# A change to a kernel

A Trainium2 kernel in Tile. Each change is traced through the code before it is run; then its result is given, and at the end why.

## The inputs

From the reference program:

~~~python
D_MODEL = 1024
BATCH = 1
SEQ = 256
DEPTH = 1
A_HEADS = 8
A_HEAD_DIM = 64
A_WIDTH = A_HEADS * A_HEAD_DIM
MOBA_BLOCK = 256
MOBA_TOPK = 3
MOBA_Q_CHUNK = 32
B_HEADS = 8
B_NOPE = 64
B_ROPE = 32
B_V = 64
B_WIDTH = B_HEADS * B_V
Q_LORA = 256
KV_LORA = 128
MLA_Q_BLOCK = 128
PEER_HEADS = 8
PEER_NKEYS = 128
PEER_EXPERTS = PEER_NKEYS * PEER_NKEYS
PEER_HALF = 128
PEER_QDIM = 2 * PEER_HALF
PEER_TOPK = 16
PEER_TOKEN_CHUNK = 128
ROPE_THETA = 10000.0
RMS_EPS = 1e-6
IN_WIDTHS = (A_WIDTH, A_WIDTH, A_WIDTH, Q_LORA, KV_LORA, B_ROPE, D_MODEL, D_MODEL)
IN_TOTAL = 3 * A_WIDTH + Q_LORA + KV_LORA + B_ROPE + 2 * D_MODEL
kernel_name = "hybrid_moba_mla_peer_block"
_drawn_inputs = setup_inputs
def setup_inputs(seed: int = 0) -> dict:
    key = jax.random.key(seed)
    ks = jax.random.split(key, 20)
    f32 = jnp.float32
    L = DEPTH
    def nrm(k, shape, scale):
        return jax.random.normal(k, shape, f32) * scale
    def gain(k, shape):
        return 1.0 + 0.02 * jax.random.normal(k, shape, f32)
    x = jax.random.normal(ks[0], (BATCH, SEQ, D_MODEL), f32)
    positions = jnp.broadcast_to(jnp.arange(SEQ, dtype=jnp.int32), (BATCH, SEQ))
    return {
        "x": x,
        "positions": positions,
        "mix_norm_g": gain(ks[1], (L, D_MODEL)),
        "w_in": nrm(ks[2], (L, D_MODEL, IN_TOTAL), D_MODEL ** -0.5),
        "q_norm_g": gain(ks[3], (L, Q_LORA)),
        "w_q_up": nrm(ks[4], (L, Q_LORA, B_HEADS * (B_NOPE + B_ROPE)), Q_LORA ** -0.5),
        "kv_norm_g": gain(ks[5], (L, KV_LORA)),
        "w_kv_up": nrm(ks[6], (L, KV_LORA, B_HEADS * (B_NOPE + B_V)), KV_LORA ** -0.5),
        "w_branch_a": nrm(ks[7], (L, A_WIDTH, D_MODEL), A_WIDTH ** -0.5),
        "w_branch_b": nrm(ks[8], (L, B_WIDTH, D_MODEL), B_WIDTH ** -0.5),
        "w_out": nrm(ks[9], (L, D_MODEL, D_MODEL), D_MODEL ** -0.5),
        "ffn_norm_g": gain(ks[10], (L, D_MODEL)),
        "w_peer_query": nrm(ks[11], (L, D_MODEL, PEER_HEADS * PEER_QDIM), D_MODEL ** -0.5),
        "peer_sub_keys_1": nrm(ks[12], (L, PEER_HEADS, PEER_NKEYS, PEER_HALF), PEER_HALF ** -0.5),
        "peer_sub_keys_2": nrm(ks[13], (L, PEER_HEADS, PEER_NKEYS, PEER_HALF), PEER_HALF ** -0.5),
        "peer_expert_u": nrm(ks[14], (L, PEER_EXPERTS, D_MODEL), D_MODEL ** -0.5),
        "peer_expert_v": nrm(ks[15], (L, PEER_EXPERTS, D_MODEL), (PEER_HEADS * PEER_TOPK) ** -0.5),
        "final_norm_g": gain(ks[16], (D_MODEL,)),
    }
def setup_inputs(seed=0):
    import zlib
    import numpy as np
    out = dict(_drawn_inputs(seed))
    spreads = {}
    factors = {'mix_norm_g': 8.0,
     'q_norm_g': 8.0,
     'kv_norm_g': 8.0,
     'ffn_norm_g': 45.906,
     'final_norm_g': 8.203}
    for name, (base, spread) in spreads.items():
        noise = np.random.default_rng([zlib.crc32(name.encode()), seed]).standard_normal(out[name].shape)
        drawn = base * np.exp(spread * noise) if base else spread * noise
        out[name] = __import__('jax').numpy.asarray(drawn.astype(out[name].dtype))
    for name, factor in factors.items():
        out[name] = (out[name] * factor).astype(out[name].dtype)
    return out
~~~

## The kernel

This version passes the check below.

~~~python
import math
from contextlib import ExitStack
import ml_dtypes
import numpy as np
import concourse.bass as bass
import concourse.tile as tile
from concourse import mybir
from concourse._compat import with_exitstack
F32 = mybir.dt.float32
F32R = mybir.dt.float32r
BF = mybir.dt.bfloat16
U32 = mybir.dt.uint32
I32 = mybir.dt.int32
AF = mybir.ActivationFunctionType
OP = mybir.AluOpType
AX = mybir.AxisListType
P = 128
T = 256
NT = 2
D = 1024
ND = 8
H = 8
EPS = 1e-6
NEG = -1.0e30
NA = 7
NCAND = 16 + 8 * NA + 8
CHUNKS = (416, 512, 512, 512, 512, 512, 512, 512)
SCALE_A = 1.0 / math.sqrt(64)
SCALE_B = 1.0 / math.sqrt(96)
NZ = 8
NB = 2
NP = 10
C_ID, C_FREQ, C_W = 0, 128, 176
B_ID, B_MASK, B_I16, B_IOTA, B_W = 0, 128, 384, 640, 1664
@with_exitstack
def block_kernel(ctx, tc, consts, constb, pos, x, g_mix, g_ffn, g_fin, w_in, g_q, w_qup, g_kv, w_kvup,
                 w_ba, w_bb, w_out, w_pq, keys, exp_u, exp_v, out):
    nc = tc.nc
    V, S, G, PE = nc.vector, nc.scalar, nc.gpsimd, nc.tensor
    ctx.enter_context(tc.manual_schedule())
    per = ctx.enter_context(tc.tile_pool(name="per", bufs=1))
    wp = ctx.enter_context(tc.tile_pool(name="wp", bufs=4))
    ps = ctx.enter_context(tc.tile_pool(name="ps", bufs=1, space=bass.MemoryType.PSUM))
    dram = ctx.enter_context(tc.tile_pool(name="dram", bufs=1, space=bass.MemoryType.DRAM))
    def acc():
        return ps.tile([P, 512], F32, name="acc", tag="acc", bufs=4)
    def sct():
        return ps.tile([P, 512], F32, name="sc", tag="sc", bufs=2)
    def trt():
        return ps.tile([P, 512], F32, name="tr", tag="tr", bufs=2)
    units = []
    def add(ap, w):
        units.append((ap, w))
        return len(units) - 1
    def flat_units(t, off, n, w):
        return [add(t[:, off + u * w: off + (u + 1) * w], w) for u in range(n)]
    def chunk_units(c):
        return flat_units(w_in, sum(CHUNKS[:c]) * 8, 4, 2 * CHUNKS[c])
    U_C = {c: chunk_units(c) for c in range(3)}
    U_QUP = flat_units(w_qup, 0, 2, 768)
    U_KVUP = flat_units(w_kvup, 0, 1, 1024)
    for c in range(3, 8):
        U_C[c] = chunk_units(c)
    U_BA = [flat_units(w_ba, 2048 * hf, 2, 1024) for hf in range(2)]
    U_BB = [flat_units(w_bb, 2048 * hf, 2, 1024) for hf in range(2)]
    U_OUT = {}
    for dq in range(2):
        for hf in range(2):
            for u in range(2):
                k = 4 * hf + 2 * dq + u
                U_OUT[hf, 2 * dq + u] = add(w_out[:, 1024 * k:1024 * (k + 1)], 1024)
    U_Q, U_U, U_V = {}, {}, {}
    def add_q(h):
        for c in range(2 * h, 2 * h + 2):
            units.append((w_pq[c * P:(c + 1) * P, :], 1024))
            U_Q[c] = len(units) - 1
    def add_u(j):
        units.append((exp_u[j], 1024))
        U_U[j] = len(units) - 1
    for h in range(H):
        add_q(h)
    for j in range(P):
        add_u(j)
    for j in range(P):
        units.append((exp_v[:, j, :], 1024))
        U_V[j] = len(units) - 1
    lo_eng = {i: True for c in range(4, 8) for i in U_C[c]}
    lo_eng.update({i: True for hf in range(2) for i in U_BA[hf]})
    lo_eng.update({U_Q[i]: True for i in range(16)})
    lo_eng.update({U_U[j]: True for j in range(NP)})
    raw, split = {}, {}
    state = {"dma": 0, "split": 0, "end": len(units)}
    def emit_dma():
        i = state["dma"]
        if i >= state["end"]:
            return
        ap, w = units[i]
        raw[i] = wp.tile([P, 1024], F32, name="raw")
        nc.sync.dma_start(raw[i][:, :w], ap)
        state["dma"] += 1
    def emit_split(later=None):
        i = state["split"]
        if i >= state["end"]:
            return
        while state["dma"] <= min(i + 3, state["end"] - 1):
            emit_dma()
        ap, w = units[i]
        r = raw.pop(i)
        hi = wp.tile([P, 1024], F32R, name="hi")
        lo = wp.tile([P, 1024], F32R, name="lo")
        S.activation(hi[:, :w], r[:, :w], AF.Copy)
        e = G if lo_eng.get(i) else V
        def lower():
            e.tensor_tensor(lo[:, :w], r[:, :w], hi[:, :w].bitcast(F32), op=OP.subtract)
        if later is None:
            lower()
        else:
            later.append(lower)
        split[i] = (hi, lo)
        state["split"] += 1
    def wget(i, ahead=2):
        while state["split"] <= min(i + ahead, state["end"] - 1):
            emit_split()
        return split.pop(i)
    def mm3(o, sh, sl, mh, ml, start, stop):
        PE.matmul(o, sh, mh, start=start, stop=False)
        PE.matmul(o, sh, ml, start=False, stop=False)
        PE.matmul(o, sl, mh, start=False, stop=stop)
    ident = per.tile([P, P], F32, name="ident")
    c16 = per.tile([P, B_IOTA - B_I16], BF, name="c16")
    i16b = c16.rearrange("p (a k) -> p a k", a=16)
    iota = per.tile([P, P, NB], BF, name="iota")
    small = per.tile([P, 64], F32, name="small")
    nc.gpsimd.memset(small[:, 63:64], -0.5)
    h2 = per.tile([P, ND, 2, T], F32R, name="h2")
    h2h, h2l = h2[:, :, 0], h2[:, :, 1]
    x2d = dram.tile([T, D], F32, name="x2d")
    gd = dram.tile([P * P * P, 1], F32, name="gd")
    gld = dram.tile([P, P, P], F32, name="gld")
    p1 = ExitStack()
    pb = p1.enter_context(tc.tile_pool(name="pb", bufs=1))
    def n4(name):
        return pb.tile([P, 1024], F32, name=name, tag="n4", bufs=8)
    def t8(name):
        return pb.tile([P, 8, T], F32R, name=name, tag="t8", bufs=4)
    zero = pb.tile([P, 512], F32, name="zero")
    nc.gpsimd.memset(zero, 0.0)
    ones = pb.tile([P, P], F32, name="ones")
    nc.gpsimd.memset(ones, 1.0)
    xt = [n4("x0"), n4("x1")]
    gr, g0 = n4("gr"), n4("g0")
    V.memset(gr, 0.0)
    nc.scalar.dma_start(g0[0:1, :], g_mix)
    nc.scalar.dma_start(ident, consts[:, C_ID:C_ID + P])
    freq = pb.tile([P, 48], F32, name="freq")
    nc.scalar.dma_start(freq, consts[:, C_FREQ:C_FREQ + 48])
    for hf in range(2):
        cs = slice(hf * 512, (hf + 1) * 512)
        for t in range(NT):
            nc.sync.dma_start(xt[t][:, cs], x[t * P:(t + 1) * P, cs])
            if hf == 0:
                emit_dma()
    for _ in range(2):
        emit_dma()
    zb = zero.bitcast(BF)
    def idle(n):
        o = sct()
        for _ in range(n):
            PE.matmul(o, zb[:, :P], zb[:, :512], start=True, stop=True)
    idle(5)
    gbp = [acc(), acc()]
    def spread(hf):
        cs = slice(hf * 512, (hf + 1) * 512)
        PE.matmul(gbp[hf], ones, gr[:, cs], start=True, stop=True)
    V.tensor_copy(gr[0:1, :512], g0[0:1, :512])
    V.tensor_copy(gr[0:1, 512:], g0[0:1, 512:])
    spread(0)
    idle(2)
    posi = pb.tile([P, 16], I32, name="posi")[:, :NT]
    nc.gpsimd.dma_start(posi, pos)
    gqb = pb.tile([P, 384], F32, name="gqb")
    cb = pb.tile([P, B_I16], BF, name="cb")
    identb = cb[:, B_ID:B_ID + P]
    maskb = cb[:, B_MASK:B_MASK + 2 * P]
    def late_constants():
        nc.gpsimd.dma_start(c16, constb[:, B_I16:B_IOTA])
        nc.gpsimd.dma_start(cb, constb[:, :B_I16])
    tok = small[:, 44:45]
    tokw = pb.tile([P, P], F32, name="tokw")
    zq = [0]
    def clear_gates():
        if zq[0] < NZ:
            w = P * P // NZ
            dst = gd[zq[0] * P * w:(zq[0] + 1) * P * w, :].rearrange("(p a c) o -> p a (c o)", p=P, c=512)
            nc.scalar.dma_start(dst, zero[:, None, :].to_broadcast([P, w // 512, 512]))
            zq[0] += 1
    def rsqrt_mean(ss, n):
        G.tensor_scalar(ss, ss, 1.0 / n, EPS, op0=OP.mult, op1=OP.add)
        G.tensor_tensor(ss, ss, small[:, 63:64], op=OP.pow)
    def quad_T(src, dh, dl, t, b0, nb=4, scale=None, ps_=trt, diag=None):
        tr = ps_()
        for b in range(nb):
            bs = slice(b * P, (b + 1) * P)
            if diag is None:
                PE.transpose(tr[:, bs], src[:, bs], ident)
            else:
                PE.matmul(tr[:, bs], src[:, bs], diag, start=True, stop=True)
        tv = tr[:, :nb * P].rearrange("p (b n) -> p b n", b=nb)
        dst = (slice(None), slice(b0, b0 + nb), slice(t * P, (t + 1) * P))
        if scale is None:
            S.activation(dh[dst], tv, AF.Copy)
            V.tensor_tensor(dl[dst], tv, dh[dst].bitcast(F32), op=OP.subtract)
        else:
            S.activation(dh[dst], tv, AF.Copy, scale=scale)
            V.scalar_tensor_tensor(dl[dst], tv, scale, dh[dst].bitcast(F32), op0=OP.mult, op1=OP.subtract)
    hTh, hTl = t8("hTh"), t8("hTl")
    xg = [n4("xg") for _ in range(NT)]
    def gain_mul(t, hf):
        cs = slice(hf * 512, (hf + 1) * 512)
        V.tensor_tensor(xg[t][:, cs], xt[t][:, cs], gbp[hf], op=OP.mult)
    def x_T(t, hf):
        quad_T(xg[t][:, hf * 512:(hf + 1) * 512], hTh, hTl, t, 4 * hf)
    rs1 = [small[:, t:t + 1] for t in range(NT)]
    def row_scales():
        for t in range(NT):
            junk = n4("junk")
            S.activation(junk, xt[t], AF.Square, accum_out=rs1[t])
            rsqrt_mean(rs1[t], D)
    nstep = [0]
    def step(ids, u, nd, w, th, tl, tiles, before=None, ahead=2):
        nstep[0] += 1
        if nstep[0] > 4 and nstep[0] % 4 == 0:
            clear_gates()
        hi, lo = wget(ids[u], ahead)
        for low in range(2):
            for t in range(NT):
                if before and not low:
                    before(t)
                sl = slice(t * P, (t + 1) * P)
                o = tiles[t][:, :w]
                for k in range(2):
                    db, ws = 2 * u + k, slice(k * w, (k + 1) * w)
                    if low:
                        PE.matmul(o, th[:, db, sl], lo[:, ws], start=False, stop=db == nd - 1)
                    else:
                        PE.matmul(o, th[:, db, sl], hi[:, ws], start=db == 0, stop=False)
                        PE.matmul(o, tl[:, db, sl], hi[:, ws], start=False, stop=False)
    def chunk(c, between=()):
        tiles = [acc(), acc()]
        for u in range(4):
            step(U_C[c], u, ND, CHUNKS[c], hTh, hTl, tiles)
            if u < len(between):
                between[u]()
        return tiles
    def first_chunk():
        tiles = [acc(), acc()]
        gain_mul(0, 0)
        gain_mul(1, 0)
        later = []
        emit_split(later)
        x_T(0, 0)
        x_T(1, 0)
        spread(1)
        later.pop()()
        gain_mul(0, 1)
        emit_split()
        gain_mul(1, 1)
        step(U_C[0], 0, ND, CHUNKS[0], hTh, hTl, tiles, ahead=1)
        step(U_C[0], 1, ND, CHUNKS[0], hTh, hTl, tiles, ahead=0, before=lambda t: t and x_T(0, 1))
        emit_split()
        x_T(1, 1)
        step(U_C[0], 2, ND, CHUNKS[0], hTh, hTl, tiles, ahead=1)
        nc.sync.dma_start(gqb[:, :256], g_q.to_broadcast([P, 256]))
        nc.sync.dma_start(gqb[:, 256:], g_kv.to_broadcast([P, 128]))
        step(U_C[0], 3, ND, CHUNKS[0], hTh, hTl, tiles)
        row_scales()
        late_constants()
        emit_split()
        return tiles
    def rope(dst, src, cs, sn, nh, half):
        tc_ = pb.tile([P, 512], F32, name="rc", tag="rc", bufs=2)
        ts_ = pb.tile([P, 512], F32, name="rs", tag="rs", bufs=2)
        w = nh * 2 * half
        sh = [P, nh, 2, half]
        s4 = src.rearrange("p h (z f) -> p h z f", z=2)
        V.tensor_tensor(tc_[:, :w].rearrange("p (h z f) -> p h z f", h=nh, z=2), s4,
                        cs[:, None, None, :].to_broadcast(sh), op=OP.mult)
        V.tensor_tensor(ts_[:, :w].rearrange("p (h z f) -> p h z f", h=nh, z=2), s4,
                        sn[:, None, None, :].to_broadcast(sh), op=OP.mult)
        c3 = tc_[:, :w].rearrange("p (h z) -> p h z", h=nh)
        s3 = ts_[:, :w].rearrange("p (h z) -> p h z", h=nh)
        G.tensor_tensor(dst[:, :, :half], c3[:, :, :half], s3[:, :, half:], op=OP.subtract)
        G.tensor_tensor(dst[:, :, half:], c3[:, :, half:], s3[:, :, :half], op=OP.add)
    posf = pb.tile([P, 32], F32, name="posf")[:, :NT]
    G.tensor_copy(posf, posi)
    ang = pb.tile([P, NT, 48], F32, name="ang")
    kk = pb.tile([P, NT, 48], F32, name="kk")
    kc = pb.tile([P, NT, 48], F32, name="kc")
    arg = pb.tile([P, 2, NT, 48], F32, name="arg")
    trig = pb.tile([P, 2, NT, 48], F32, name="trig")
    trs = pb.tile([P, 2, NT, 32], F32, name="trs")
    def token_numbers():
        V.scalar_tensor_tensor(tokw.rearrange("p (a k) -> p a k", a=8), i16b[:, :8], 16.0,
                               i16b.rearrange("p k a -> p a k")[:, :8], op0=OP.mult, op1=OP.add)
        V.tensor_copy(iota, tokw[:, :, None].to_broadcast([P, P, NB]))
        V.tensor_tensor(tokw, ident, tokw, op=OP.mult)
        V.tensor_reduce(tok, tokw, AX.X, OP.add)
    def angles():
        for t in range(NT):
            G.tensor_scalar(ang[:, t], freq, posf[:, t:t + 1], None, op0=OP.mult)
        MAGIC = 1.5 * 2.0 ** 23
        C1 = 6.28125
        C2 = float(np.float32(np.round((2 * math.pi - C1) * 2 ** 20) / 2 ** 20))
        C3 = 2 * math.pi - C1 - C2
        for w in range(2):
            G.tensor_scalar(kk, ang, 1.0 / (2 * math.pi), 0.25 if w == 0 else 0.0, op0=OP.mult, op1=OP.add)
            G.tensor_scalar(kk, kk, MAGIC, None, op0=OP.add)
            G.tensor_scalar(kk, kk, MAGIC, None, op0=OP.subtract)
            a = arg[:, w]
            for c, prev in ((C1, ang), (C2, a), (C3, a)):
                G.tensor_scalar(kc, kk, -c, None, op0=OP.mult)
                G.tensor_tensor(a, kc, prev, op=OP.add)
            if w == 0:
                G.tensor_scalar(a, a, math.pi / 2, None, op0=OP.add)
            G.tensor_scalar(a, a, 3.1415925, -3.1415925, op0=OP.min, op1=OP.max)
    def sines():
        S.activation(trig, arg, AF.Sin)
        for t in range(NT):
            V.tensor_scalar(trs[:, :, t], trig[:, :, t, :32], rs1[t], None, op0=OP.mult)
    angles()
    lat = first_chunk()
    sines()
    cTh = pb.tile([P, 3, T], F32R, name="cTh")
    cTl = pb.tile([P, 3, T], F32R, name="cTl")
    kpe = pb.tile([P, NT, 32], F32, name="kpe")
    cn = [n4("cn"), n4("cn")]
    def latent_sums(t):
        c = cn[t]
        S.activation(c[:, :416], lat[t][:, :416], AF.Copy, scale=rs1[t])
        for k, (a, b) in enumerate(((0, 256), (256, 384))):
            ss = small[:, 4 + 2 * t + k:5 + 2 * t + k]
            S.activation(c[:, 512 + a:512 + b], c[:, a:b], AF.Square, accum_out=ss)
            rsqrt_mean(ss, b - a)
    def latent_norm(t):
        c = cn[t]
        for k, (a, b) in enumerate(((0, 256), (256, 384))):
            ss = small[:, 4 + 2 * t + k:5 + 2 * t + k]
            V.scalar_tensor_tensor(c[:, 512 + a:512 + b], c[:, a:b], ss, gqb[:, a:b], op0=OP.mult, op1=OP.mult)
        rope(kpe[:, t:t + 1, :], c[:, None, 384:416], trig[:, 0, t, 32:48], trig[:, 1, t, 32:48], 1, 16)
    for t in range(NT):
        latent_sums(t)
    qk_n = [n4("qk"), n4("qk")]
    qaT = pb.tile([P, 4, T], F32, name="qaT", tag="t4", bufs=4)
    kaT = pb.tile([P, 4, T], F32, name="kaT", tag="t4", bufs=4)
    def qa_evac(tiles, which):
        for t in range(NT):
            rope(qk_n[t][:, which * 512:(which + 1) * 512].rearrange("p (h z) -> p h z", h=H),
                 tiles[t].rearrange("p (h z) -> p h z", h=H), trs[:, 0, t], trs[:, 1, t], H, 32)
    def qa_T(which, dst):
        for t in range(NT):
            tr = trt()
            for b in range(4):
                PE.transpose(tr[:, b * P:(b + 1) * P],
                             qk_n[t][:, which * 512 + b * P:which * 512 + (b + 1) * P], ident)
            S.activation(dst[:, :, t * P:(t + 1) * P], tr.rearrange("p (b n) -> p b n", b=4), AF.Copy)
    qps = chunk(1, (lambda: latent_norm(0), lambda: latent_norm(1)))
    qa_evac(qps, 0)
    for t in range(NT):
        quad_T(cn[t][:, 512:], cTh, cTl, t, 0, nb=3)
    kps = chunk(2, (token_numbers,))
    qa_evac(kps, 1)
    qa_T(0, qaT)
    qb_n = [n4("qb"), n4("qb")]
    kb_n = [n4("kb"), n4("kb")]
    vb = [pb.tile([P, 512], F32, name="vb", tag="v", bufs=4) for _ in range(NT)]
    va = [pb.tile([P, 512], F32, name="va", tag="v", bufs=4) for _ in range(NT)]
    for hf in range(2):
        tiles = [acc(), acc()]
        hi, lo = wget(U_QUP[hf])
        for t in range(NT):
            sl = slice(t * P, (t + 1) * P)
            for b in range(2):
                bs = slice(b * 384, (b + 1) * 384)
                mm3(tiles[t][:, :384], cTh[:, b, sl], cTl[:, b, sl], hi[:, bs], lo[:, bs], b == 0, b == 1)
        for t in range(NT):
            src = tiles[t][:, :384].rearrange("p (h z) -> p h z", h=4)
            dst = qb_n[t][:, hf * 384:(hf + 1) * 384].rearrange("p (h z) -> p h z", h=4)
            S.activation(dst[:, :, :64], src[:, :, :64], AF.Copy)
            rope(dst[:, :, 64:], src[:, :, 64:], trig[:, 0, t, 32:48], trig[:, 1, t, 32:48], 4, 16)
    hi, lo = wget(U_KVUP[0])
    for hf in range(2):
        for t in range(NT):
            sl = slice(t * P, (t + 1) * P)
            kd = kb_n[t][:, :768].rearrange("p (h z) -> p h z", h=H)
            ku = acc()
            cs = slice(hf * 512, (hf + 1) * 512)
            mm3(ku, cTh[:, 2, sl], cTl[:, 2, sl], hi[:, cs], lo[:, cs], True, True)
            kv = ku.rearrange("p (h z) -> p h z", h=4)
            S.activation(kd[:, 4 * hf:4 * hf + 4, :64], kv[:, :, :64], AF.Copy)
            V.tensor_copy(vb[t][:, hf * 256:(hf + 1) * 256].rearrange("p (h z) -> p h z", h=4), kv[:, :, 64:])
            if hf == 0:
                G.tensor_copy(kd[:, :, 64:], kpe[:, t:t + 1, :].to_broadcast([P, H, 32]))
    vps = chunk(3)
    qa_T(1, kaT)
    for t in range(NT):
        S.activation(va[t], vps[t], AF.Copy, scale=rs1[t])
    qbT = t8("qbT")
    kbT = t8("kbT")
    def mla_T(src, dst, t, hf):
        tr = acc()
        for b in range(4):
            h = 4 * hf + b
            PE.transpose(tr[:96, b * P:(b + 1) * P], src[t][:, h * 96:(h + 1) * 96], ident)
        V.tensor_copy(dst.bitcast(F32)[:96, 4 * hf:4 * hf + 4, t * P:(t + 1) * P],
                      tr[:96].rearrange("p (b n) -> p b n", b=4))
    mla_steps = [(s, d, t, hf) for s, d in ((qb_n, qbT), (kb_n, kbT)) for t in range(NT) for hf in range(2)]
    ya = pb.tile([P, NT, 512], F32, name="ya", tag="y", bufs=2)
    yb = pb.tile([P, NT, 512], F32, name="yb", tag="y", bufs=2)
    heads = []
    for h in range(H):
        r = slice((h % 2) * 64, (h % 2) * 64 + 64)
        heads.append((qaT[r, h // 2, :], kaT[r, h // 2, :], va, h, SCALE_A, ya))
    for h in range(H):
        heads.append((qbT.bitcast(F32)[:96, h, :], kbT.bitcast(F32)[:96, h, :], vb, h, SCALE_B, yb))
    live = {}
    def att_a(i):
        q, k, v, h, sc, y = heads[i]
        s = sct()
        PE.matmul(s[:, :256], q[:, 128:], k, start=True, stop=False, skip_group_check=True)
        PE.matmul(s[:, 256:384], q[:, :128], k[:, :128], start=False, stop=False, skip_group_check=True)
        PE.matmul(s[:, 128:384], identb, maskb, start=False, stop=True, skip_group_check=True)
        st = pb.tile([P, 16], F32, name="st", tag="st", bufs=4)
        V.tensor_reduce(st[:, 0:1], s[:, 256:384], AX.X, OP.max)
        V.tensor_reduce(st[:, 1:2], s[:, :256], AX.X, OP.max)
        V.tensor_scalar(st[:, 2:4], st[:, 0:2], -sc, None, op0=OP.mult)
        p = pb.tile([P, 384], F32, name="p", tag="p", bufs=2)
        S.activation(p[:, :128], s[:, 256:384], AF.Exp, bias=st[:, 2:3], scale=sc, accum_out=st[:, 4:5])
        S.activation(p[:, 128:], s[:, :256], AF.Exp, bias=st[:, 3:4], scale=sc, accum_out=st[:, 5:6])
        live[i] = (p, st)
    def att_b(i):
        p, st = live[i]
        tr = trt()
        for b in range(3):
            PE.transpose(tr[:, b * P:(b + 1) * P], p[:, b * P:(b + 1) * P], ident)
        pt = pb.tile([P, 384], F32, name="pt", tag="pt", bufs=2)
        V.tensor_copy(pt, tr[:, :384])
        live[i] = (pt, st, tr)
    def att_c(i):
        q, k, v, h, sc, y = heads[i]
        pt, st, tr = live.pop(i)
        hs = slice(h * 64, (h + 1) * 64)
        PE.matmul(tr[:, 384:448], pt[:, :128], v[0][:, hs], start=True, stop=True)
        PE.matmul(tr[:, 448:512], pt[:, 128:256], v[0][:, hs], start=True, stop=False)
        PE.matmul(tr[:, 448:512], pt[:, 256:384], v[1][:, hs], start=False, stop=True)
        V.reciprocal(st[:, 6:8], st[:, 4:6])
        V.tensor_tensor(y[:, :, hs], tr[:, 384:512].rearrange("p (t z) -> p t z", t=2),
                        st[:, 6:8, None].to_broadcast([P, 2, 64]), op=OP.mult)
    tg = [[pb.tile([P, 1024], F32, name=f"tg{g}{t}") for t in range(NT)] for g in range(2)]
    rsh = small[:, 12:14]
    V.tensor_scalar(rsh, small[:, 0:2], 0.5, None, op0=OP.mult)
    yT = {}
    def y_T(y, g, t):
        if t == 0:
            yT[g] = [pb.tile([P, 4, T], F32R, name=f"yT{g}{k}", tag="t4", bufs=4) for k in range(2)]
        quad_T(y[:, t], yT[g][0], yT[g][1], t, 0, ps_=acc)
    def gate_gen(c):
        tiles = [acc(), acc()]
        for u in range(4):
            step(U_C[4 + c], u, ND, 512, hTh, hTl, tiles)
            if u == 3:
                for t in range(NT):
                    S.activation(tg[c // 2][t][:, (c % 2) * 512:(c % 2 + 1) * 512], tiles[t], AF.Tanh,
                                 scale=rsh[:, t:t + 1])
            yield
    def branch_gen(g, hf):
        tiles = [acc(), acc()]
        cs = slice(hf * 512, (hf + 1) * 512)
        for u in range(2):
            step((U_BA, U_BB)[g][hf], u, 4, 512, yT[g][0], yT[g][1], tiles)
            if u == 1:
                for t in range(NT):
                    V.scalar_tensor_tensor(tg[g][t][:, cs], tg[g][t][:, cs], 1.0, tiles[t], op0=OP.add, op1=OP.mult)
                    if g == 1:
                        V.tensor_tensor(tg[1][t][:, cs], tg[1][t][:, cs], tg[0][t][:, cs], op=OP.add)
            yield
    def fillers():
        for c in range(4):
            yield from gate_gen(c)
        for hf in range(2):
            yield from branch_gen(0, hf)
    fill = fillers()
    def filler():
        next(fill, None)
    NHD = 2 * H
    for i in range(NHD + 2):
        if i < NHD:
            att_a(i)
        if i < 8:
            mla_T(*mla_steps[i])
        filler()
        if 0 < i <= NHD:
            att_b(i - 1)
        if i > 1:
            att_c(i - 2)
        if i in (11, 12):
            y_T(ya, 0, i - 11)
    filler()
    for t in range(NT):
        y_T(yb, 1, t)
    filler()
    filler()
    mTh, mTl = t8("mTh"), t8("mTl")
    def merge_T(hf):
        for t in range(NT):
            quad_T(tg[1][t][:, hf * 512:(hf + 1) * 512], mTh, mTl, t, 4 * hf, scale=0.5)
    for _ in branch_gen(1, 0):
        pass
    bb1 = branch_gen(1, 1)
    next(bb1)
    merge_T(0)
    for _ in bb1:
        pass
    gb = n4("gb")
    nc.gpsimd.dma_start(gb, g_ffn.to_broadcast([P, D]))
    wo = [[acc(), acc()], [acc(), acc()]]
    for hf in range(2):
        for u in range(2):
            step({k: U_OUT[hf, k] for k in range(4)}, u, ND, 512, mTh, mTl, wo[hf])
            if (hf, u) == (0, 0):
                merge_T(1)
    x2 = [n4("x2") for _ in range(NT)]
    hg = [n4("hg") for _ in range(NT)]
    ss2 = small[:, 32:38]
    dg = [gqb[:, t * P:(t + 1) * P] for t in range(NT)]
    def residual(t, a, b, k, last_part=None):
        cs = slice(a, b)
        if last_part is None:
            V.tensor_tensor(x2[t][:, cs], wo[a // 512][t][:, a % 512:a % 512 + b - a], xt[t][:, cs], op=OP.add)
        else:
            V.tensor_tensor(x2[t][:, cs], x2[t][:, cs], last_part[:, :b - a], op=OP.add)
        S.activation(tg[0][t][:, cs], x2[t][:, cs], AF.Square, accum_out=ss2[:, 2 * k + t:2 * k + t + 1])
    def h2_gain(t, a, b):
        V.tensor_tensor(hg[t][:, a:b], x2[t][:, a:b], gb[:, a:b], op=OP.mult)
    def h2_T(t, hf, ps_=trt):
        quad_T(hg[t][:, hf * 512:(hf + 1) * 512], h2h, h2l, t, 4 * hf, ps_=ps_, diag=dg[t])
    wl = {(hf, u): wget(U_OUT[hf, 2 + u], 0) for hf in range(2) for u in range(2)}
    def out_mm(t, a, b, own=None):
        sl = slice(t * P, (t + 1) * P)
        hf, c0 = divmod(a, 512)
        for k in range(4):
            hi, lo = wl[hf, k // 2]
            cs = slice((k % 2) * 512 + c0, (k % 2) * 512 + c0 + b - a)
            o = wo[hf][t][:, c0:c0 + b - a] if own is None else own[:, :b - a]
            mm3(o, mTh[:, 4 + k, sl], mTl[:, 4 + k, sl], hi[:, cs], lo[:, cs], own is not None and k == 0, k == 3)
    def sq_sum(t, k, last=False):
        ss = ss2[:, t:t + 1]
        if k == 0:
            V.tensor_scalar(ss, ss, 1.0 / D, EPS, op0=OP.mult, op1=OP.add)
        else:
            V.scalar_tensor_tensor(ss, ss2[:, 2 * k + t:2 * k + t + 1], 1.0 / D, ss, op0=OP.mult, op1=OP.add)
        if last:
            G.tensor_tensor(ss, ss, small[:, 63:64], op=OP.pow)
            S.activation(dg[t], ident, AF.Copy, scale=ss)
    for hf in range(2):
        out_mm(0, 512 * hf, 512 * hf + 512)
        residual(0, 512 * hf, 512 * hf + 512, hf)
        h2_gain(0, 512 * hf, 512 * hf + 512)
        sq_sum(0, hf, hf == 1)
    lower = []
    emit_split(lower)
    out_mm(1, 0, 512)
    residual(1, 0, 512, 0)
    h2_gain(1, 0, 512)
    out_mm(1, 512, 768)
    residual(1, 512, 768, 1)
    V.tensor_tensor(x2[1][:, 768:], wo[1][1][:, 256:], xt[1][:, 768:], op=OP.add)
    sq_sum(1, 0)
    h2_gain(1, 512, 768)
    sq_sum(1, 1)
    own = sct()
    out_mm(1, 768, 1024, own)
    residual(1, 768, 1024, 2, own)
    h2_gain(1, 768, 1024)
    sq_sum(1, 2, True)
    lower.pop()()
    h2_T(0, 0, acc)
    h2_T(0, 1)
    idle(2)
    h2_T(1, 0)
    h2_T(1, 1, acc)
    for t in range(NT):
        nc.sync.dma_start(x2d[t * P:(t + 1) * P, :], x2[t])
    p1.close()
    mp = ctx.enter_context(tc.tile_pool(name="mp", bufs=1))
    gm = mp.tile([P, P, T], F32, name="gm")
    at = [0]
    def temp(cols):
        a = at[0]
        n = -(-cols // T)
        at[0] = a + n
        return gm[:, P - a - n:P - a, :].rearrange("p a b -> p (a b)")[:, :cols]
    HG = H // 2
    BT = [(t, g) for t in range(NT) for g in range(2)]
    def chk(ap):
        return ap.rearrange("p (c h k) -> p c h k", c=2, h=HG)
    kt = temp(2 * H * P).rearrange("p (c n) -> p c n", n=P)
    nc.sync.dma_start(kt, keys)
    mval = {b: chk(temp(P)) for b in BT}
    midx = {b: chk(temp(P).bitcast(U32)) for b in BT}
    cand = {b: temp(HG * NCAND).rearrange("p (h c) -> p h c", h=HG) for b in BT}
    bpos = {b: temp(HG * 16).bitcast(U32).rearrange("p (h k) -> p h k", h=HG) for b in BT}
    best = {b: temp(64).rearrange("p (h k) -> p h k", h=HG) for b in BT}
    dec = temp(6 * 64).rearrange("p (c k) -> p c k", c=6)
    oh = temp(1024).bitcast(BF).rearrange("p (h a k) -> p h a k", h=H, a=16)
    ix = temp(P).bitcast(BF).rearrange("p (h z) -> p h z", z=2)
    ab = temp(64).bitcast(BF).rearrange("p (c h k) -> p c h k", c=2, h=HG)
    rep = [temp(P) for _ in range(2)]
    ij = temp(P).rearrange("p (c k) -> p c k", c=2)
    sel = temp(3 * P).rearrange("p (c k) -> p c k", c=3)
    gate = [mp.tile([P, 64], F32, name=f"gate{g}") for g in range(2)]
    addr = [mp.tile([P, 64], U32, name=f"addr{g}") for g in range(2)]
    ijT = mp.tile([P, 2, P], BF, name="ijT")
    gTh = mp.tile([P, P], F32R, name="gTh")
    gTl = mp.tile([P, P], F32, name="gTl")
    gsum = small[:, 48:52]
    T0, T1 = slice(0, P), slice(P, T)
    held = []
    gp = ctx.enter_context(tc.tile_pool(name="gp", bufs=4))
    def spill():
        while held:
            k, g = held.pop()
            nc.sync.dma_start(gld[k], g)
    def gelu_in(j, so, keep=False):
        S.activation(gm[:, j, T0], so[:, T0], AF.Gelu)
        gl = gp.tile([P, P], F32, name="gs", bufs=3)
        S.activation(gl, so[:, T1], AF.Gelu)
        if keep:
            V.tensor_tensor(gm[:, j, T1], gm[:, j, T1], gl, op=OP.mult)
        else:
            spill()
            held.append((j, gl))
    def u_mm(j):
        hi, lo = wget(U_U[j])
        s = sct()
        so = s[:, :T]
        for b in range(ND):
            bs = slice(b * P, (b + 1) * P)
            PE.matmul(so, hi[:, bs], h2h[:, b, :], start=b == 0, stop=False)
            PE.matmul(so, hi[:, bs], h2l[:, b, :], start=False, stop=False)
            PE.matmul(so, lo[:, bs], h2h[:, b, :], start=False, stop=b == ND - 1)
        return so
    def u_narrow(j, keep=False):
        gelu_in(j, u_mm(j), keep)
    def u_wide(j):
        hi, lo = wget(U_U[j])
        s = trt() if j & 2 else sct()
        for b in range(ND):
            PE.matmul(s, hi[:, b * P:(b + 1) * P], h2[:, b].rearrange("p z n -> p (z n)"), start=b == 0, stop=False)
        for b in range(ND):
            PE.matmul(s[:, :T], lo[:, b * P:(b + 1) * P], h2h[:, b, :], start=False, stop=b == ND - 1)
        return s
    def u_sum(s):
        u = gp.tile([P, T], F32, name="us", tag="us", bufs=3)
        S.activation(u, s[:, T:], AF.Copy)
        V.tensor_tensor(u, u, s[:, :T], op=OP.add)
        return u
    pend = []
    def u_block(j, keep=False, between=None):
        u = u_sum(pend[0][1]) if pend else None
        if between:
            between()
        new = j, u_wide(j)
        if pend:
            gelu_in(pend.pop()[0], u, keep)
        pend.append(new)
    def u_end(keep=False):
        j, s = pend.pop()
        gelu_in(j, u_sum(s), keep)
    qs = {}
    p2 = ExitStack()
    qp = p2.enter_context(tc.tile_pool(name="qp", bufs=1))
    def query(n):
        hi, lo = wget(U_Q[n])
        q = sct()
        for k, (w, m) in enumerate(((hi, h2h), (hi, h2l), (lo, h2h))):
            for b in range(ND):
                PE.matmul(q[:, :T], w[:, b * P:(b + 1) * P], m[:, b, :], start=k == 0 and b == 0, stop=k == 2 and b == ND - 1)
        qs[n] = qp.tile([P, T], F32, name="qt", bufs=4)
        S.activation(qs[n], q[:, :T], AF.Copy)
    def scores(n):
        s = acc()[:, :T].rearrange("p (t n) -> p t n", t=NT)
        qt = qs.pop(n)
        for t in range(NT):
            PE.matmul(s[:, t, :], qt[:, t * P:(t + 1) * P], kt[:, n, :], start=True, stop=True)
        g, r = divmod(n // 2, HG)
        top16([(mval[t, g][:, n % 2, r, :], midx[t, g][:, n % 2, r, :], s[:, t, :], rep[t]) for t in range(NT)])
    def top16(jobs):
        n = range(len(jobs))
        for val, idx, src, r in jobs:
            V.max(val[:, 0:8], src)
        for val, idx, src, r in jobs:
            V.match_replace(r, val[:, 0:8], src, -3.0e38)
        for val, idx, src, r in jobs:
            V.max_index(idx[:, 0:8], val[:, 0:8], src)
        for val, idx, src, r in jobs:
            V.max(val[:, 8:16], r)
        for val, idx, src, r in jobs:
            V.max_index(idx[:, 8:16], val[:, 8:16], r)
    def candidates(b):
        m, c = mval[b], cand[b]
        V.tensor_tensor(c[:, :, 0:16], m[:, 0, :, 0:1].to_broadcast([P, HG, 16]), m[:, 1], op=OP.add)
        V.tensor_tensor(c[:, :, 16:16 + 8 * NA].rearrange("p h (a b) -> p h a b", a=NA),
                        m[:, 0, :, 1:1 + NA, None].to_broadcast([P, HG, NA, 8]),
                        m[:, 1, :, None, 0:8].to_broadcast([P, HG, NA, 8]), op=OP.add)
        V.tensor_tensor(c[:, :, 16 + 8 * NA:], m[:, 0, :, 1 + NA:16],
                        m[:, 1, :, 0:1].to_broadcast([P, HG, 8]), op=OP.add)
    def retrieve_top(b, h):
        c, pos = cand[b], bpos[b]
        top16([(best[b][:, h + k, :], pos[:, h + k, :], c[:, h + k, :], rep[k][:, :NCAND]) for k in range(2)])
    def gates(b):
        t, g = b
        return sel[:, 2, g * 64:(g + 1) * 64] if t else gate[g]
    def gate_in(b):
        V.tensor_tensor(gates(b).rearrange("p (h k) -> p h k", h=HG), best[b],
                        best[b][:, :, 0:1].to_broadcast([P, HG, 16]), op=OP.subtract)
    def gate_exp(b):
        S.activation(gates(b), gates(b), AF.Exp)
    def gate_norm(b):
        e = gates(b).rearrange("p (h k) -> p h k", h=HG)
        V.tensor_reduce(gsum, e, AX.X, OP.add)
        V.reciprocal(gsum, gsum)
        V.tensor_tensor(e, e, gsum[:, :, None].to_broadcast([P, HG, 16]), op=OP.mult)
    def decode(b):
        d = dec
        pf = bpos[b].rearrange("p h k -> p (h k)")
        V.tensor_copy(ix, midx[b].rearrange("p c h k -> p (c h k)")[:, :, None].to_broadcast([P, P, 2]))
        V.tensor_scalar(d[:, 0].bitcast(U32), pf, 3, None, op0=OP.logical_shift_right)
        V.tensor_scalar(d[:, 1].bitcast(U32), pf, 7, None, op0=OP.bitwise_and)
        V.tensor_copy(d[:, 4], pf)
        V.tensor_copy(d[:, 3], d[:, 0].bitcast(U32))
        V.tensor_copy(d[:, 5], d[:, 1].bitcast(U32))
        V.tensor_scalar(d[:, 0], d[:, 3], 1.0, 8.0, op0=OP.is_equal, op1=OP.mult)
        V.scalar_tensor_tensor(d[:, 5], d[:, 4], 15.5 + 8 * NA, d[:, 5], op0=OP.is_lt, op1=OP.mult)
        V.tensor_scalar(d[:, 3], d[:, 3], -1.0, 0.0, op0=OP.add, op1=OP.max)
        V.tensor_tensor(ab[:, 1].rearrange("p h k -> p (h k)"), d[:, 5], d[:, 0], op=OP.add)
        V.scalar_tensor_tensor(ab[:, 0].rearrange("p h k -> p (h k)"), d[:, 4], -float(8 + 8 * NA), d[:, 3],
                               op0=OP.add, op1=OP.max)
    def pick_keys(b, k):
        abv = ab.rearrange("p c h k -> p (c h) k")
        if k == 0:
            V.tensor_tensor(oh, abv[:, :, None, :].to_broadcast([P, H, 16, 16]),
                            i16b[:, None, :, :].to_broadcast([P, H, 16, 16]), op=OP.is_equal)
            return
        o2 = oh.rearrange("p h a (k z) -> p (h a) k z", z=2)
        V.tensor_tensor(o2, o2, ix[:, :, None, :].to_broadcast([P, P, 8, 2]), op=OP.mult)
    def fold_keys(b):
        n = 8
        while n > 1:
            V.tensor_tensor(oh[:, :, :n], oh[:, :, :n], oh[:, :, n:2 * n], op=OP.add)
            n //= 2
        o4 = oh.rearrange("p (c h) a k -> p c h a k", c=2)
        t, g = b
        dst = sel[:, 0:2, g * 64:(g + 1) * 64] if t else ij
        V.tensor_tensor(dst.rearrange("p c (h k) -> p c h k", h=HG), o4[:, :, :, 0], o4[:, :, :, 1], op=OP.add)
        if t == 0:
            V.scalar_tensor_tensor(ij[:, 0], ij[:, 1], float(P), ij[:, 0], op0=OP.mult, op1=OP.add)
            V.tensor_scalar(addr[g], ij[:, 0], float(P), tok, op0=OP.mult, op1=OP.add)
    SYNC = mybir.DependencyInfo(mybir.DependencyClass.Sync, mybir.DependencyReason.DATA)
    ends = []
    def post(g):
        for h in range(HG):
            own = []
            for k in range(16):
                c = slice(16 * h + k, 16 * h + k + 1)
                i = nc.gpsimd.indirect_dma_start(
                    out=gd[:, :], out_offset=bass.IndirectOffsetOnAxis(ap=addr[g][:, c], axis=0),
                    in_=gate[g][:, c], in_offset=None, compute_op=OP.add if g or h else OP.bypass).ins
                nc.gpsimd.nop()
                for m in own:
                    tc.declare_no_dep(i, m, reason="other experts")
                if k == 0:
                    for m in ends:
                        tc.add_manual_dep(i, m.name, SYNC, reason="same tokens, next head")
                own.append(i)
            ends[:] = own
    BO = ((0, 0), (1, 0), (0, 1), (1, 1))
    def find():
        for b in BO:
            candidates(b)
            retrieve_top(b, 0)
            yield
            retrieve_top(b, 2)
            gate_in(b)
            yield
    def read():
        for b in BO:
            decode(b)
            yield
            yield
            pick_keys(b, 0)
            yield
            if b == BO[0]:
                for e in BO:
                    gate_exp(e)
            yield
            pick_keys(b, 1)
            yield
            gate_norm(b)
            fold_keys(b)
            if b[0] == 0:
                post(b[1])
            yield
            yield
    work = find()
    for n in range(2 * H):
        query(n)
        if n:
            scores(n - 1)
        if n > H and n % 2:
            next(work)
    done = [0]
    def more_u(n):
        for _ in range(n):
            (u_narrow if done[0] < NP else u_block)(done[0])
            done[0] += 1
    more_u(1)
    scores(2 * H - 1)
    p2.close()
    for _ in range(4):
        more_u(1)
        next(work)
    while done[0] < NP - 2:
        more_u(1)
    for _ in read():
        more_u(1)
    def index_T():
        tr = trt()
        for k in range(2):
            PE.transpose(tr[:, k * P:(k + 1) * P], sel[:, k], ident)
        S.activation(ijT, tr[:, :2 * P].rearrange("p (k n) -> p k n", k=2), AF.Copy)
    def gate_T():
        tr = trt()
        PE.transpose(tr[:, :P], sel[:, 2], ident)
        S.activation(gTh, tr[:, :P], AF.Copy)
        V.tensor_tensor(gTl, tr[:, :P], gTh.bitcast(F32), op=OP.subtract)
    more_u(1)
    index_T()
    gate_T()
    more_u(1)
    p3 = ExitStack()
    op = p3.enter_context(tc.tile_pool(name="op", bufs=2))
    NQ = P // NB
    ohi, ohj, ohw, gps = {}, {}, {}, {}
    def onehots(q):
        if q < NQ:
            qs_ = slice(q * NB, (q + 1) * NB)
            ohj[q] = op.tile([P, P, NB], BF, name="oj")
            V.tensor_tensor(ohj[q], ijT[:, 1, None, qs_].to_broadcast([P, P, NB]), iota, op=OP.is_equal)
            ohi[q] = op.tile([P, NB, P], F32R, name="oi")
            V.tensor_tensor(ohi[q], ijT[:, 0, qs_, None].to_broadcast([P, NB, P]),
                            iota[:, None, :, 0].to_broadcast([P, NB, P]), op=OP.is_equal)
    def weigh(q):
        if q < NQ:
            o = ohj.pop(q)
            ohw[q] = op.tile([P, NB, 2, P], F32R, name="ow")
            for k in range(NB):
                t = slice(q * NB + k, q * NB + k + 1)
                S.activation(ohw[q][:, k, 0], o[:, :, k], AF.Copy, scale=gTh.bitcast(F32)[:, t])
                V.tensor_scalar(ohw[q][:, k, 1], o[:, :, k], gTl[:, t], None, op0=OP.mult)
    def scatter(q):
        oi, ow = ohi.pop(q), ohw.pop(q)
        gps[q] = acc().rearrange("p (t z n) -> p t z n", t=NB, z=2)
        for k in range(NB):
            PE.matmul(gps[q][:, k], oi[:, k], ow[:, k], start=True, stop=True)
    def place(q):
        gv = gps.pop(q).rearrange("p t z n -> p z n t")
        dst = gm[:, :, P + q * NB:P + (q + 1) * NB]
        S.activation(dst, gv[:, 0], AF.Copy)
        V.tensor_tensor(dst, dst, gv[:, 1], op=OP.add)
    onehots(0)
    weigh(0)
    onehots(1)
    more_u(1)
    def pair(q):
        weigh(q + 1)
        onehots(q + 2)
    for q in range(NQ):
        scatter(q)
        u_block(done[0], between=lambda: pair(q))
        done[0] += 1
        place(q)
        if q % 3 == 2:
            more_u(1)
    u_end()
    spill()
    p3.close()
    NS = done[0]
    while done[0] < P - 5:
        u_block(done[0], True)
        done[0] += 1
    if pend:
        u_end(True)
    vp = ctx.enter_context(tc.tile_pool(name="vp", bufs=6))
    av, rl = {}, {}
    gview = gd.rearrange("(j i t) o -> j i (t o)", j=P, i=P)
    def reload(j):
        if j < P:
            rl[j] = gp.tile([P, T], F32, name="rl", tag="us", bufs=3)
            i = nc.sync.dma_start(rl[j][:, T0], gview[j]).ins
            for m in ends:
                tc.add_manual_dep(i, m.name, SYNC, reason="gates of all heads")
            if j < NS:
                nc.sync.dma_start(rl[j][:, T1], gld[j])
    def a_mult(j):
        if j < P:
            w = T if j < NS else P
            V.tensor_tensor(gm[:, j, :w], gm[:, j, :w], rl.pop(j)[:, :w], op=OP.mult)
    def a_split(j):
        ah = vp.tile([P, T], F32R, name="ah", tag="s1")
        al = vp.tile([P, T], F32R, name="al", tag="s1")
        S.activation(ah, gm[:, j, :], AF.Copy)
        V.tensor_tensor(al, gm[:, j, :], ah.bitcast(F32), op=OP.subtract)
        av[j] = (ah, al)
    yo = [[acc(), acc()], [acc(), acc()]]
    LAST = 3
    def v_mm(j, t, a=0, b=1024, own=None):
        hi, lo, ah, al = vv[j]
        sl = slice(t * P, (t + 1) * P)
        cuts = [(c, min(c + 512, b)) for c in range(a, b, 512)]
        for st, mv in ((ah, hi), (ah, lo), (al, hi)):
            for c, d in cuts:
                o = yo[t][c // 512][:, c % 512:c % 512 + d - c] if own is None else own[:, :d - c]
                last = P - 1 - LAST if own is None and (t, c) == (1, 512) else P - 1
                PE.matmul(o, st[:, sl], mv[:, c:d], start=j == (0 if own is None else P - LAST) and mv is hi and st is ah,
                          stop=j == last and st is al)
    vv = {}
    for j in range(3):
        reload(j)
    for j in range(done[0], P):
        if j == P - 3:
            a_mult(0)
            a_mult(1)
            a_split(0)
        u_narrow(j, True)
    for j in range(P):
        if j + 1 < P:
            a_split(j + 1)
        a_mult(j + 2)
        reload(j + 3)
        vv[j] = (*wget(U_V[j]), *av.pop(j))
        if j < P - LAST:
            for t in range(NT):
                v_mm(j, t)
            del vv[j]
    def spent(k):
        return gm[:, 4 * k:4 * k + 4, :].rearrange("p a b -> p (a b)")
    xr = [spent(t) for t in range(NT)]
    gf, xo = spent(2), spent(3)
    xg = [spent(4 + t) for t in range(NT)]
    for t in range(NT):
        nc.sync.dma_start(xr[t], x2d[t * P:(t + 1) * P, :])
    nc.sync.dma_start(gf, g_fin.to_broadcast([P, D]))
    ssf = small[:, 40:44]
    ssl = small[:, 52:53]
    def last_add(t, a, b, ss, own=None):
        cs = slice(a, b)
        p = yo[t][a // 512][:, a % 512:a % 512 + b - a] if own is None else own[:, :b - a]
        V.tensor_tensor(xr[t][:, cs], xr[t][:, cs], p, op=OP.add)
        S.activation(xo[:, cs], xr[t][:, cs], AF.Square, accum_out=ss)
    def last_gain(e, t, a, b):
        e.tensor_tensor(xg[t][:, a:b], xr[t][:, a:b], gf[:, a:b], op=OP.mult)
    def last_sum(t, part=None, last=False):
        ss = ssf[:, t:t + 1]
        if part is None:
            V.tensor_scalar(ss, ss, 1.0 / D, EPS, op0=OP.mult, op1=OP.add)
        else:
            V.scalar_tensor_tensor(ss, part, 1.0 / D, ss, op0=OP.mult, op1=OP.add)
        if last:
            G.tensor_tensor(ss, ss, small[:, 63:64], op=OP.pow)
    def finish(t, a, b, e, q):
        ss = ssf[:, t:t + 1]
        if e is S:
            S.activation(xg[t][:, a:b], xg[t][:, a:b], AF.Copy, scale=ss)
        else:
            e.tensor_scalar(xg[t][:, a:b], xg[t][:, a:b], ss, None, op0=OP.mult)
        q.dma_start(out[t * P:(t + 1) * P, a:b], xg[t][:, a:b])
    for j in range(P - LAST, P):
        v_mm(j, 0)
    for j in range(P - LAST, P):
        v_mm(j, 1, 0, 512)
    own = [trt(), sct()]
    for k in range(2):
        for j in range(P - LAST, P):
            v_mm(j, 1, 512 + 256 * k, 768 + 256 * k, own[k])
    s0, s1 = ssf[:, 2:3], ssf[:, 3:4]
    last_add(0, 0, 512, ssf[:, 0:1])
    last_gain(G, 0, 0, 512)
    last_add(0, 512, 1024, s0)
    V.tensor_tensor(xr[1][:, 512:], xr[1][:, 512:], yo[1][1], op=OP.add)
    last_gain(V, 0, 512, 1024)
    last_sum(0)
    last_sum(0, s0, True)
    last_add(1, 0, 512, ssf[:, 1:2])
    finish(0, 0, 512, V, nc.sync)
    finish(0, 512, 1024, G, nc.sync)
    last_add(1, 512, 768, s1, own[0])
    last_add(1, 768, 1024, ssl, own[1])
    last_sum(1)
    last_sum(1, s1)
    last_gain(V, 1, 512, 1024)
    last_sum(1, ssl, True)
    V.scalar_tensor_tensor(xg[1][:, :512], xr[1][:, :512], ssf[:, 1:2], gf[:, :512], op0=OP.mult, op1=OP.mult)
    nc.sync.dma_start(out[P:2 * P, :512], xg[1][:, :512])
    finish(1, 512, 1024, S, nc.scalar)
_OUTS = [((T, D), 'float32')]
def _constants():
    c = np.zeros((P, C_W), np.float32)
    c[:, C_ID:C_ID + P] = np.eye(P)
    for o, dim in ((0, 64), (32, 32)):
        f = np.float32(10000.0) ** (-np.arange(0, dim, 2, dtype=np.float32) / np.float32(dim))
        c[:, C_FREQ + o:C_FREQ + o + dim // 2] = f.astype(np.float32)
    b = np.zeros((P, B_W), np.float32)
    b[:, B_ID:B_ID + P] = np.eye(P)
    b[:, B_MASK:B_MASK + 2 * P] = np.where(np.arange(2 * P)[None, :] % P <= np.arange(P)[:, None], 0.0, NEG)
    b[:, B_I16:B_I16 + 256] = np.repeat(np.arange(16), 16)
    b[:, B_IOTA:B_IOTA + 1024] = np.repeat(np.arange(P), 8)
    return c, b.astype(ml_dtypes.bfloat16)
def _layout(x, positions, mix_norm_g, w_in, q_norm_g, w_q_up, kv_norm_g, w_kv_up, w_branch_a, w_branch_b,
            w_out, ffn_norm_g, w_peer_query, peer_sub_keys_1, peer_sub_keys_2, peer_expert_u,
            peer_expert_v, final_norm_g):
    def halves(a, nd, n):
        a = np.asarray(a)[0].reshape(nd, P, 2, n)
        return a.transpose(1, 2, 0, 3).reshape(P, 2 * nd * n)
    c32, c16 = _constants()
    w = np.asarray(w_in)[0]
    edges = {0: 1536, 1: 0, 2: 512, 3: 1024, 4: 1952, 5: 2464, 6: 2976, 7: 3488}
    wi = np.concatenate([w[:, edges[c]:edges[c] + n].reshape(8, P, n).transpose(1, 0, 2).reshape(P, 8 * n)
                         for c, n in enumerate(CHUNKS)], axis=1)
    wq = np.asarray(w_peer_query)[0].reshape(8, P, 16, P).transpose(2, 1, 0, 3).reshape(16 * P, 1024)
    k1, k2 = np.asarray(peer_sub_keys_1)[0], np.asarray(peer_sub_keys_2)[0]
    kt = np.stack([k1, k2], axis=1).transpose(3, 0, 1, 2).reshape(P, 16, P)
    u = np.asarray(peer_expert_u)[0].reshape(P, P, 8, P).transpose(1, 3, 2, 0).reshape(P, P, 1024)
    v = np.asarray(peer_expert_v)[0].reshape(P, P, 1024)
    return {
        "consts": c32,
        "constb": c16,
        "pos": np.asarray(positions).reshape(NT, P).T,
        "x": np.asarray(x)[0],
        "g_mix": np.asarray(mix_norm_g),
        "g_ffn": np.asarray(ffn_norm_g),
        "g_fin": np.asarray(final_norm_g)[None],
        "w_in": wi,
        "g_q": np.asarray(q_norm_g),
        "w_qup": halves(w_q_up, 2, 384),
        "g_kv": np.asarray(kv_norm_g),
        "w_kvup": np.asarray(w_kv_up)[0],
        "w_ba": halves(w_branch_a, 4, 512),
        "w_bb": halves(w_branch_b, 4, 512),
        "w_out": halves(w_out, 8, 512),
        "w_pq": wq,
        "keys": kt,
        "exp_u": u,
        "exp_v": v,
    }
def kernel(**inputs):
    import concourse.bacc as _bacc
    import concourse.tile as _tile
    from concourse import mybir as _mybir
    from concourse.bass_utils import run_bass_kernel_spmd as _run
    nc = _bacc.Bacc("TRN2", target_bir_lowering=False, num_devices=1)
    arrays, args = {}, []
    for name, a in _layout(**inputs).items():
        a = np.ascontiguousarray(a)
        arrays[f"in_{name}_dram"] = a
        args.append(nc.dram_tensor(f"in_{name}_dram", a.shape, _mybir.dt.from_np(a.dtype), kind="ExternalInput").ap())
    for i, (shape, dtype) in enumerate(_OUTS):
        dt = _mybir.dt.from_np(np.dtype(dtype))
        args.append(nc.dram_tensor(f"out_{i}_dram", shape, dt, kind="ExternalOutput").ap())
    with _tile.TileContext(nc) as tc:
        block_kernel(tc, *args)
    r = _run(nc, [arrays], core_ids=[0])
    return r.results[0]["out_0_dram"].reshape(1, T, D)
~~~

## The check

Each version is built for the chip and then run in the instruction-level simulator with its race detector on. The run must end, and the outputs must be finite and agree with the reference within bounds. A version can fail by a data race, a semaphore race, a deadlock, NaN or inf, wrong values, a read of memory that it has not written, or a refusal by the build. The simulator fills memory that was never written with NaN and refuses most reads of bytes that still belong to an earlier tile. Tile gives a tile its slot at its first write; tiles of one tag take their slots in the order in which the code first writes them, while other ready work may be reordered; a deadlock over slots is found when the kernel is built.

## Change 1, to the kernel above

~~~diff
--- before.py
+++ after.py
@@ -158,10 +158,8 @@
         cs = slice(hf * 512, (hf + 1) * 512)
         for t in range(NT):
             nc.sync.dma_start(xt[t][:, cs], x[t * P:(t + 1) * P, cs])
-            if hf == 0:
-                emit_dma()
-    for _ in range(2):
-        emit_dma()
+        for _ in range(2):
+            emit_dma()
     zb = zero.bitcast(BF)
     def idle(n):
         o = sct()
@@ -256,9 +254,9 @@
         tiles = [acc(), acc()]
         gain_mul(0, 0)
         gain_mul(1, 0)
+        x_T(0, 0)
         later = []
         emit_split(later)
-        x_T(0, 0)
         x_T(1, 0)
         spread(1)
         later.pop()()
@@ -891,15 +889,9 @@
         place(q)
         if q % 3 == 2:
             more_u(1)
-    u_end()
     spill()
     p3.close()
     NS = done[0]
-    while done[0] < P - 5:
-        u_block(done[0], True)
-        done[0] += 1
-    if pend:
-        u_end(True)
     vp = ctx.enter_context(tc.tile_pool(name="vp", bufs=6))
     av, rl = {}, {}
     gview = gd.rearrange("(j i t) o -> j i (t o)", j=P, i=P)
@@ -912,7 +904,7 @@
             if j < NS:
                 nc.sync.dma_start(rl[j][:, T1], gld[j])
     def a_mult(j):
-        if j < P:
+        if j in rl:
             w = T if j < NS else P
             V.tensor_tensor(gm[:, j, :w], gm[:, j, :w], rl.pop(j)[:, :w], op=OP.mult)
     def a_split(j):
@@ -934,14 +926,13 @@
                 PE.matmul(o, st[:, sl], mv[:, c:d], start=j == (0 if own is None else P - LAST) and mv is hi and st is ah,
                           stop=j == last and st is al)
     vv = {}
-    for j in range(3):
-        reload(j)
+    ahead = {P - 4: (lambda: reload(0),), P - 3: (lambda: a_mult(0), lambda: reload(1)),
+             P - 2: (lambda: a_mult(1), lambda: a_split(0), lambda: reload(2)), P - 1: (lambda: a_mult(2),)}
     for j in range(done[0], P):
-        if j == P - 3:
-            a_mult(0)
-            a_mult(1)
-            a_split(0)
-        u_narrow(j, True)
+        for f in ahead.get(j, ()):
+            f()
+        u_block(j, True)
+    u_end(True)
     for j in range(P):
         if j + 1 < P:
             a_split(j + 1)
@@ -1007,8 +998,8 @@
     last_add(1, 768, 1024, ssl, own[1])
     last_sum(1)
     last_sum(1, s1)
+    last_sum(1, ssl, True)
     last_gain(V, 1, 512, 1024)
-    last_sum(1, ssl, True)
     V.scalar_tensor_tensor(xg[1][:, :512], xr[1][:, :512], ssf[:, 1:2], gf[:, :512], op0=OP.mult, op1=OP.mult)
     nc.sync.dma_start(out[P:2 * P, :512], xg[1][:, :512])
     finish(1, 512, 1024, S, nc.scalar)
~~~

### Trace

1. The diff in order.
 - Input loads: the first four weight loads (pool `wp`, tag `raw`, 4 buffers) are issued two after each half of `x`.
 - `first_chunk`: `x_T(0, 0)` moves ahead of `emit_split(later)`. It touches one `tr` bank and `hTh`/`hTl`.
 - After the `q` loop: `u_end()` and the `while done[0] < P - 5` loop go, with the second `u_end(True)`. `spill()`, `p3.close()` and `NS = done[0]` stay.
 - `a_mult`: the guard becomes `if j in rl`.
 - Last experts: `u_narrow` becomes `u_block(j, True)` plus `u_end(True)`. Calls of `reload`, `a_mult` and `a_split` for 0 to 2 are spread by the dict `ahead`. Tag `us` (3 buffers) and the `sc`/`tr` banks are involved.
 - Tail: `last_sum(1, ssl, True)` moves before `last_gain(V, 1, 512, 1024)`.

2. Loads. Before, two units went out in the first half and two after it; now two go out per half. Both give units 0 to 3 in order, in four `raw` slots. `emit_split` for unit 0 wants `state["dma"]` above 3, which is 4 already, so it adds none. The x loads stay on sync with the same destinations. Only arrival times differ.

3. `first_chunk`. Does `x_T(0, 0)` need anything that `emit_split` made? It reads `xg[0][:, :512]`, written by `gain_mul(0, 0)`, and `ident`, loaded on the scalar queue. It writes `hTh`/`hTl` for t=0. `emit_split(later)` reads `raw[0]` and writes `hi`; the lower part is still popped after `spread(1)` and before the first `step`, whose `lo` matmuls read it. ScalarE takes the transpose copy first and the split second, and neither waits on the other. This closes.

4. The count of experts at the end of the loop decides the third hunk.
 - `more_u(1)` gives 1; four rounds give 5; `while done[0] < NP - 2` gives 8.
 - `read()` yields 7 times for each of four blocks, 28 in all, giving 36.
 - Two `more_u(1)` calls around the transposes give 38; one after `onehots(1)` gives 39.
 - `NQ` is 64: each trip adds 1, and `q % 3 == 2` holds for 2, 5, ..., 62, which is 21 trips. 39 + 64 + 21 = 124.
 Hence `NS` is 124, and the old `while done[0] < P - 5` (123) never ran. Removing it changes nothing by itself.

5. What does `pend` hold there? From expert 10 on, `u_block(j)` finishes the previous expert, if one is pending, and appends `(j, u_wide(j))`. The last trip is q=63, with 63 % 3 = 0, so its `u_block(123)` is the last call. It runs `gelu_in(122, u, False)`, which spills 121 and leaves `held = [(122, gl)]`; then `pend = [(123, s)]`.
 Previously `u_end()` ran `gelu_in(123, ..., False)`, which spilled 122 and held 123, and the following `spill()` wrote `gld[123]`.
 Now `spill()` writes `gld[122]` only, and expert 123 is still pending in PSUM.

6. Who finishes expert 123? The loop `for j in range(done[0], P)` starts at 124. `u_block(124, True)` takes `u_sum(pend[0][1])` and calls `gelu_in(123, u, True)`. With `keep` true, the branch is `V.tensor_tensor(gm[:, j, T1], gm[:, j, T1], gl, op=OP.mult)`, with no `held.append`. The gates in `gm[:, 123, T1]` were placed by all 64 `place(q)` calls, so this product itself is right for the second token tile. `gld[123]` gets no write here.

7. Does something later still treat 123 as spilled? `reload(j)` has `if j < NS: nc.sync.dma_start(rl[j][:, T1], gld[j])`, and 123 < 124 is true. At the final loop's j=120, `reload(123)` reads `gld[123]`, 128 x 128 floats. At j=121, `a_mult(123)` has `w = T` and multiplies `gm[:, 123, T1]` by those bytes. The only writer of `gld` is `nc.sync.dma_start(gld[k], g)` in `spill`, fed by `held`. After step 5 no entry with k=123 ever exists. `gd` has `clear_gates` to fill it, but `gld` has nothing of the kind. So slice 123 of `gld` is read without having been written, on every schedule. Its NaN fill would go through `a_split(123)` into all the second tile's outputs.

8. The rest of this hunk. Tag `us` in first-write order: rl0, u123, rl1, u124, rl2, u125, u126, u127.
 - `ahead[125]` runs `a_mult(0)` before `reload(1)`; `ahead[126]` runs `a_mult(1)` and `a_split(0)` before `reload(2)`; `ahead[127]` runs `a_mult(2)`.
 - rl0's reader `a_mult(0)` is earlier on VectorE than the sum that completes u124, rl1's reader `a_mult(1)` is earlier than the sum that completes u125, and u124 is freed by its GELUs. No cycle of waits shows.
 - In the final loop, `a_mult(j + 2)` at j=0 finds 2 already popped and skips it; `reload(3)` follows, and j=1 multiplies 3. At j=126, `a_mult(128)` finds nothing in `rl`. The guard is sound.

9. PSUM. 124 and 125 have `j & 2` equal to 0 and use `sc`; 126 and 127 use `tr`. At most two wide tiles live at once, the pending one and the new one. `yo` holds the four `acc` banks, which `u_wide` does not use. `wget` still takes units in increasing order.

10. `reload(0)` keeps its wait on the `ends` scatters in the sync queue before some weight loads. Those scatters depend on `addr`, `gate` and cleared `gd`, all issued long before, so none needs a later sync load. The manual edges to each of `ends` are still added.

11. Tail. `last_sum(1, ssl, True)` reads `ssl`, written by `last_add(1, 768, 1024, ssl, own[1])`, and the sum in `ssf[:, 1:2]`. The moved `last_gain` reads `xr[1]` and `gf` and writes `xg[1]`, disjoint from it. Both readers of the scale still come later. No fault.

12. Weighing. One fault was found, and it is certain: the removed `u_end()` leaves expert 123 on the kept path while `NS` is still 124, so `reload(123)` loads `gld[123]`, which nobody wrote. NaN in the output is a consequence of that read and comes after it; a simulator that reports only the value would show it as E. The forecast is a read of unwritten memory.

Verdict before the run: it reads memory that it has not written, or goes out of bounds (chance of passing: 3 in 100).

### Result

The version produced NaN or inf.

~~~text
NonfiniteError: gld_76 has 16384 nan elements, 100%
~~~

## Trying a fix

Step 7 found this fault: the 16384 NaN elements of `gld_76`, 100 percent, match the 128 x 128 slice `gld[123]` that `reload(123)` reads. `NS` must exclude the pending expert; lowering it serves `reload` and `a_mult` together and keeps the removed `u_end()` removed.

~~~diff
--- before.py
+++ after.py
@@ -892,5 +892,5 @@
     spill()
     p3.close()
-    NS = done[0]
+    NS = done[0] - len(pend)
     vp = ctx.enter_context(tc.tile_pool(name="vp", bufs=6))
     av, rl = {}, {}
~~~

With one entry in `pend`, `NS` becomes 123. `reload(123)` then loads only the `T0` half, and `a_mult(123)` multiplies only that half, so the product already kept in `gm[:, 123, T1]` is neither lost nor doubled. Experts 0 to 122 are all spilled. No tile or DMA is added. The remaining risk is a second fault in the reordered `us` slots or moved reloads; the recount of slots shows no cycle, so passing is likely. Chance of passing: 88 in 100.

The patched version passed the check.

The run confirms that lowering the bound to 123 closes the fault and shows no second one; it was not made on a chip. The patch cures it: `T1` of expert 123 is no longer loaded or multiplied again. No overlap and no part of the change is given up. By the code, and not run, a `u_end()` restored before `spill()` would also do, but it takes back part of the change. The other hunks ran only together, so none is proven alone.

## Why change 1 failed

The rule comes from the code: `NS` must count the experts that went through `held`, not those that were issued. In the kernel before the change, `u_end()` ahead of `spill()` sent the pending expert through `held`, so the two counts were equal.

A chip would be harmed too (not run): with no fill, stale DRAM bytes would multiply `gm[:, 123, T1]`, the second token tile's part, a second factor that does not belong there.

The trace in hindsight. The cause was reached: steps 4 to 7 decided it. What they call expert 123 is index 123 of `exp_u` and `exp_v`, which carries 128 of the 16384 experts. Step 12 misjudged how the event is reported: "NaN in the output is a consequence of that read and comes after it" is true of the output, but the message names NaN in `gld` itself, so the check likely stopped at the load. The pass of the patched version bears out, for the simulator and for all the hunks together, what steps 2, 3 and 8 to 11 expected. No deciding step rested on left-out lines.

To carry over. When a flush such as `u_end()` is removed from a pipelined loop, recount the boundary taken from the issue counter (`NS = done[0]`): the item still pending may finish on the other path, so the reader's bound must count the items that were sent to the store, not all the items that were issued.
